# A change to a kernel

A Trainium2 kernel in Tile. Each change is traced through the code before it is run; then its result is given, and at the end why.

## The inputs

From the reference program:

~~~python
D_MODEL = 2048
BATCH = 1
SEQ = 256
DEPTH = 2
EXPAND = 2
D_INNER = EXPAND * D_MODEL
N_MIXERS = 2
N_GLA = (DEPTH + 1) // 2
N_RET = DEPTH // 2
EPS = 1e-6
GLA_HEADS = 4
GLA_DK = D_MODEL // 2
GLA_HEAD_K = GLA_DK // GLA_HEADS
GLA_HEAD_V = D_INNER // GLA_HEADS
GLA_GATE_RANK = 16
GLA_GATE_TEMP = 16.0
GLA_CHUNK = 64
RET_HEADS = 8
RET_DK = D_MODEL
RET_HEAD_K = RET_DK // RET_HEADS
RET_HEAD_V = D_INNER // RET_HEADS
RET_CHUNK = 64
ROPE_BASE = 10000.0
kernel_name = "hybrid_gla_retnet_trunk"
_drawn_inputs = setup_inputs
def setup_inputs(seed: int = 0) -> dict:
    key = jax.random.key(seed)
    ks = jax.random.split(key, 16)
    nrm = lambda k, shape, fan_in: jax.random.normal(k, shape, jnp.float32) * fan_in ** -0.5
    x = jax.random.normal(ks[0], (BATCH, SEQ, D_MODEL), jnp.float32)
    offsets = jax.random.randint(ks[1], (BATCH, 1), 0, 1024, dtype=jnp.int32)
    positions = offsets + jnp.arange(SEQ, dtype=jnp.int32)[None, :]
    gla_in = 2 * GLA_DK + 2 * D_INNER
    ret_in = 2 * RET_DK + 2 * D_INNER
    return {
        "x": x,
        "positions": positions,
        "gla_norm": 1.0 + 0.02 * jax.random.normal(ks[2], (N_GLA, D_MODEL), jnp.float32),
        "gla_w_in": nrm(ks[3], (N_GLA, D_MODEL, gla_in), D_MODEL),
        "gla_w_a1": nrm(ks[4], (N_GLA, D_MODEL, GLA_GATE_RANK), D_MODEL),
        "gla_w_a2": nrm(ks[5], (N_GLA, GLA_GATE_RANK, GLA_DK), GLA_GATE_RANK),
        "gla_b_a": 0.1 * jax.random.normal(ks[6], (N_GLA, GLA_DK), jnp.float32),
        "gla_head_g": 1.0 + 0.02 * jax.random.normal(ks[7], (N_GLA, D_INNER), jnp.float32),
        "gla_w_out": nrm(ks[8], (N_GLA, D_INNER, D_MODEL), D_INNER),
        "ret_norm": 1.0 + 0.02 * jax.random.normal(ks[9], (N_RET, D_MODEL), jnp.float32),
        "ret_w_in": nrm(ks[10], (N_RET, D_MODEL, ret_in), D_MODEL),
        "ret_gn_g": 1.0 + 0.02 * jax.random.normal(ks[11], (N_RET, D_INNER), jnp.float32),
        "ret_gn_b": 0.02 * jax.random.normal(ks[12], (N_RET, D_INNER), jnp.float32),
        "ret_w_out": nrm(ks[13], (N_RET, D_INNER, D_MODEL), D_INNER),
        "final_norm": 1.0 + 0.02 * jax.random.normal(ks[14], (D_MODEL,), jnp.float32),
    }
def setup_inputs(seed=0):
    import zlib
    import numpy as np
    out = dict(_drawn_inputs(seed))
    spreads = {}
    factors = {'gla_head_g': 4.294,
     'ret_norm': 2.983,
     'ret_gn_g': 6.26,
     'ret_gn_b': 6.318,
     'final_norm': 2.78}
    for name, (base, spread) in spreads.items():
        noise = np.random.default_rng([zlib.crc32(name.encode()), seed]).standard_normal(out[name].shape)
        drawn = base * np.exp(spread * noise) if base else spread * noise
        out[name] = __import__('jax').numpy.asarray(drawn.astype(out[name].dtype))
    for name, factor in factors.items():
        out[name] = (out[name] * factor).astype(out[name].dtype)
    return out
~~~

## The kernel

This version passes the check below. Parts that the changes do not touch are left out, as marked.

~~~python
from collections import deque
from contextlib import ExitStack
import numpy as np
import concourse.bass as bass
import concourse.tile as tile
from concourse import mybir
from concourse._compat import with_exitstack
F32 = mybir.dt.float32
F32R = mybir.dt.float32r
BF16 = mybir.dt.bfloat16
I32 = mybir.dt.int32
AF = mybir.ActivationFunctionType
ALU = mybir.AluOpType
P = 128
SEQ = 256
D = 2048
EPS = 1e-6
NKT = D // P
GW = 512
SUB = 2
NSUB = NKT // SUB
QK = 4
LOOK = 3
DMA_LOOK = 6
NRAW = 8
GLA_H, RET_H, HK = 4, 8, 256
LEVELS = [1, 2, 4, 8, 16, 32, 64]
SCALE = 1.0 / 16.0
TWO_PI = 2.0 * np.pi
def _two_pi_pieces(count):
    whole = 6283185307179586476925286766559005768394
    unit = 10**39
    out, taken = [], 0
    for i in range(count):
        shift = 5 + 8 * i
        upto = whole * 2**shift // unit
        out.append(float(upto - taken * 2**8 if i else upto) / 2.0**shift)
        taken = upto
    return out
MAGIC = 1.5 * 2.0**23
PI_F32 = float(np.nextafter(np.float32(np.pi), np.float32(0)))
S_GN, S_HG, S_RN, S_BA, S_IF = 0, 16, 48, 64, 72
S_N = 73
S_HEAD = 16
WARM = 10
SPARE = {"lc": ("ao", "rqk", "rv", "rg", "ro"), "qk": ("ao", "ro")}
def _spare(load):
    return [NRAW + n for n, kinds in enumerate(SPARE.values()) if load[0][0] in kinds]
def _plan():
    loads, subs = [], []
    def load(gid, j):
        loads.append((gid, j))
        return len(loads) - 1
    def use(c, pre=None, post=()):
        subs.append((c, pre, post))
    def plain(gid, js=range(NSUB)):
        for j in js:
            use(load(gid, j))
    def pair(g, v, q=None, order=None):
        order = (order or UNIT).split()
        x = [load(g, 0), load(g, 1)] if order[0] == "P1" else []
        z = []
        later = max(("P3", "P6"), key=order.index)
        for n, tok in enumerate(order):
            kind, i = tok[0], tok[1:]
            if kind in "qvg":
                plain({"q": q, "v": v, "g": g}[kind], [int(i)])
            elif tok == "z":
                z += [load(v, 2), load(v, 3)]
            elif tok == "P2":
                plain(g, [2, 3])
            else:
                if tok == "P1" and not x:
                    x += [load(g, 0), load(g, 1)]
                for j in range(2):
                    post = []
                    if tok == later:
                        post.append((z[j], (v, j)))
                    if tok == "P1":
                        post.append((x[j], (v, j)))
                    if tok == "P6":
                        post.append((x[j], (g, 2 + j)))
                    use(z[j] if tok in ("P3", "P7") else x[j], z[j] if tok == "P6" else None, post)
    def out_cols_of(name, half, cut, joint):
        for c in (0, 2):
            cols = [(name, half, c + n) for n in range(2)]
            if joint[c // 2]:
                pair(cols[1], cols[0])
                continue
            late = [range(NSUB)] if c or not cut else [range(cut), range(cut, NSUB)]
            for js in late:
                for x in cols:
                    plain(x, js)
    for half in range(2):
        for h in (2 * half, 2 * half + 1):
            plain(("aqk", h))
            for g in (2 * h, 2 * h + 1):
                if g in JOINT["a"]:
                    pair(("ag", g), ("av", g))
                else:
                    plain(("av", g))
                    plain(("ag", g))
        out_cols_of("ao", half, 0, JOINT["ao", half])
    for half in range(2):
        for h in range(4 * half, 4 * half + 4):
            pair(("rg", h), ("rv", h), ("rqk", h), ret_order(h))
        if half == 0:
            out_cols_of("ro", half, CUT, JOINT["ro", half])
    col = [("ro", 1, c) for c in range(4)]
    plain(col[0], range(CUT))
    plain(col[3], range(HEAD))
    plain(col[0], range(CUT, NSUB))
    pair(col[2], col[1])
    plain(col[3], range(HEAD, NSUB))
    places = {k: n for n, k in enumerate(loads)}
    for _, _, post in subs:
        for _, k in post:
            places.setdefault(k, len(places))
    last = {}
    for i, (c, pre, post) in enumerate(subs):
        last[c] = i
        if pre is not None:
            last[pre] = max(last.get(pre, i), i)
    free = [-1 - n for n in range(NRAW)] + [-1] * len(SPARE)
    buf = []
    for c in range(len(loads)):
        b = min([*range(NRAW), *_spare(loads[c])], key=lambda n: free[n])
        buf.append(b)
        free[b] = last[c]
    return loads, subs, places, last, buf
UNIT = "P1 v4 z P3 v5 P5 v6 P6 P2 v7 P7 g4 g5 P8 g6 g7"
MIXED = "q0 q1 P1 q2 q3 q4 z P5 q5 P6 q6 q7 P2 P3 v4 v5 v6 P7 v7 g4 g5 P8 g6 g7"
WHOLE = " ".join(f"q{j}" for j in range(NSUB)) + " " + UNIT
def ret_order(h):
    return MIXED if h % 4 else WHOLE
CUT = 6
HEAD = 4
EARLY = 2
JOINT = {
    "a": (5, 7),
    ("ao", 0): (True, True),
    ("ao", 1): (False, True),
    ("ro", 0): (False, True),
    ("ro", 1): (False, False),
}
@with_exitstack
def kernel_body(
    ctx: ExitStack,
    tc: tile.TileContext,
    w_all: bass.AP,
    x_head: bass.AP,
    x_t: bass.AP,
    x_n: bass.AP,
    positions: bass.AP,
    smalls: bass.AP,
    w_a1: bass.AP,
    w_a2: bass.AP,
    gn_g: bass.AP,
    gn_b: bass.AP,
    final_norm: bass.AP,
    ident_in: bass.AP,
    mask_in: bass.AP,
    dmat: bass.AP,
    out: bass.AP,
):
    nc = tc.nc
    pool = lambda name, bufs, **kw: ctx.enter_context(tc.tile_pool(name=name, bufs=bufs, **kw))
    one = pool("one", 1)
    rs_p = pool("rs", 1)
    raw_p = pool("raw", 1)
    hi_p = pool("hi", 4)
    lo_p = pool("lo", 4)
    v_p = pool("v", 2)
    o_p = pool("o", 2)
    sg_p = pool("sg", 2)
    t4_p = pool("t4", 4)
    sc_p = pool("sc", 1)
    gn_p = pool("gn", 3)
    st_p = pool("st", 4)
    psum = bass.MemoryType.PSUM
    acc_p = pool("acc", 1, space=psum)
    lev_p = pool("lev", 2, space=psum)
    mis_p = pool("mis", 2, space=psum)
    dram_p = pool("dram", 1, space=bass.MemoryType.DRAM)
    mm = nc.tensor.matmul
    keep = tc.keep_in_program_order
    def const(shape, name, dtype=F32):
        return one.tile(shape, dtype, tag=name, name=name)
    loads, subs, places, last_use, bufs = _plan()
    raws, splits = {}, {}
    emitted = {"raw": 0, "sub": 0}
    held = {}
    added = set()
    slots = deque(range(4))
    cur = {}
    last0 = len(subs) - (NSUB - HEAD)
    def acc(n, name, shape=(P, GW), which=None):
        out = []
        for i in range(n):
            k = slots[0] if which is None else which[i]
            if which is None:
                slots.rotate(-1)
            out.append(acc_p.tile(list(shape), F32, tag=f"acc{k}", name=f"{name}{i}"))
        return out
    def block(key):
        return w_all[places[key]].rearrange("p (k n) -> p k n", n=GW)
    def emit_raw(parts=1):
        c = emitted["raw"]
        if bufs[c] < NRAW:
            t = raw_p.tile([P, SUB, GW], F32, tag=f"raw{bufs[c]}", name=f"raw{c}")
        else:
            t = t4_p.tile([P, SUB, GW], F32, tag=list(SPARE)[bufs[c] - NRAW], name=f"raw{c}", bufs=1)
        src = block(loads[c])
        step = SUB // parts
        raws[c] = t
        held[bufs[c]] = c
        emitted["raw"] += 1
        def load(k, n=1):
            sl = slice(k * step, (k + n) * step)
            nc.sync.dma_start(t[:, sl, :], src[:, sl, :])
        if parts > 1:
            return load
        load(0)
    def emit_raws(c):
        c = cur["load"] = max(c, cur.get("load", 0))
        while emitted["raw"] < len(loads):
            n = emitted["raw"]
            h = held.get(bufs[n])
            if n > c and (n > c + DMA_LOOK + len(_spare(loads[n])) or (h is not None and last_use[h] >= emitted["sub"])):
                break
            emit_raw()
    def split_tiles(i):
        if i < last0:
            hi = hi_p.tile([P, SUB, GW], F32R, tag="hi", name=f"hi{i}")
            lo = lo_p.tile([P, SUB, GW], F32R, tag="lo", name=f"lo{i}")
            return hi, lo
        j = i - last0
        hi = xhl[:, j * SUB : (j + 1) * SUB].rearrange("p k a t -> p k (a t)")
        return hi, t4_p.tile([P, SUB, GW], F32R, tag="t4", name=f"tail{j}")
    def emit_split(pieces=1, between=None):
        i = emitted["sub"]
        c, pre, post = subs[i]
        emit_raws(c)
        src = raws[c]
        for n in range(i + 1, min(i + 1 + EARLY, len(subs))):
            at, by = subs[n][:2]
            if by is not None and n not in added:
                added.add(n)
                nc.vector.tensor_tensor(raws[at], raws[at], raws[by], ALU.add)
        hi, lo = split_tiles(i)
        step = SUB // pieces
        for k in range(pieces):
            sl = slice(k * step, (k + 1) * step)
            a = nc.scalar.activation(hi[:, sl], src[:, sl], AF.Copy)
            b = nc.vector.tensor_tensor(lo[:, sl], src[:, sl], hi[:, sl].bitcast(F32), ALU.subtract)
            if i >= last0 - 4:
                keep(a)
                keep(b)
            if i == 0:
                first(a, b)
                if k == 0:
                    between()
        splits[i] = (hi, lo)
        emitted["sub"] += 1
        for n, key in post:
            nc.gpsimd.dma_start(raws[n], block(key), accum_op=ALU.add)
        emit_raws(c)
    state = {"sub": 0}
    side = deque()
    def advance(n=1):
        for _ in range(n):
            while side:
                try:
                    next(side[0])
                    break
                except StopIteration:
                    side.popleft()
    def drain_side():
        while side:
            advance()
    def next_weights():
        i = state["sub"]
        while emitted["sub"] <= min(i + LOOK, len(subs) - 1):
            emit_split(2 if emitted["sub"] == 1 else 1)
        state["sub"] += 1
        return splits.pop(i)
    def mm3(ps, lhs, kt, t, hi, lo, q, begin=0, end=NKT):
        xh = lhs[:, kt, 0, t * P : (t + 1) * P]
        xl = lhs[:, kt, 1, t * P : (t + 1) * P]
        pin = keep if begin else lambda x: x
        onto = {"skip_group_check": True} if begin else {}
        pin(mm(ps, xh, hi[:, q, :], start=kt == 0, stop=False, **onto))
        pin(mm(ps, xh, lo[:, q, :], start=False, stop=False, **onto))
        pin(mm(ps, xl, hi[:, q, :], start=False, stop=kt == end - 1, **onto))
    def group_x(lhs, name, hook=None, deadline=None):
        ps = acc(2, f"{name}_ps")
        steps_x(ps, lhs, range(NSUB), hook, deadline)
        return ps
    def steps_x(ps, lhs, js, hook=None, deadline=None, end=NSUB):
        for j in js:
            if j == deadline:
                drain_side()
            hi, lo = next_weights()
            for q in range(SUB):
                for t in range(2):
                    mm3(ps[t], lhs, j * SUB + q, t, hi, lo, q, end=end * SUB)
            if hook is not None:
                hook(j)
            advance()
    def step_w(rhs, ps, j, given=True, early=False):
        hi, lo = next_weights()
        last = j == NSUB - 1
        pieces = lambda q, p: [(q, p + c, w) for w in (1, 0) for c in range(2)]
        if early:
            order = [(q, c, w) for q in range(SUB) for w in (1, 0) for c in range(4)]
        elif last or (j == 0 and given):
            order = [x for p in (0, 2) for q in range(SUB) for x in pieces(q, p)]
        else:
            order = [x for q in range(SUB) for p in (0, 2) for x in pieces(q, p)]
        if last:
            order = [x for x in order if x[0] < SUB - 1 or x[1] > 1]
            tail = [(SUB - 1, c, w) for w in (0, 1) for c in range(2)]
            at = SUB * 2
            order[at:at] = tail
            order[-4:] = order[-2:] + order[-4:-2]
        for n, (q, c, w) in enumerate(order):
            kt = j * SUB + q
            part = (hi if w else lo)[:, q, c * P : (c + 1) * P]
            if w:
                x = mm(ps[c], part, rhs[:, kt, :, :], start=kt == 0, stop=kt == NKT - 1)
            else:
                x = mm(ps[c][:, 0, :], part, rhs[:, kt, 0, :], start=False, stop=False)
            if n or early:
                keep(x)
    def group_w(rhs, name, extra=None, ps=None):
        given = ps is not None
        ps = ps or acc(4, f"{name}_ps", (P, 2, SEQ))
        for j in range(NSUB):
            step_w(rhs, ps, j, given, j < 3 and extra is not None and not given)
            if extra is not None:
                extra(j)
            advance()
        return ps
    def evac_w(ps, dst, name):
        tmp = t4_p.tile([P, 4, SEQ], F32, tag="t4", name=f"{name}_h2")
        with tc.high_priority():
            for c in range(4):
                nc.scalar.activation(tmp[:, c, :], ps[c][:, 1, :], AF.Copy)
                halves = lambda a: a.rearrange("p (z t) -> p z t", z=2)
                to = dst[:, c // 2, :].rearrange("p (z k t) -> p z k t", z=2, k=2)[:, :, c % 2, :]
                nc.vector.tensor_tensor(to, halves(ps[c][:, 0, :]), halves(tmp[:, c, :]), ALU.add)
    begun, closed = set(), set()
    def three(ps, xh, xl, hi, lo, q, stop):
        start, again = id(ps) not in begun, {"skip_group_check": id(ps) in closed}
        begun.add(id(ps))
        pin = keep if cur.get("pin") else lambda x: x
        pin(mm(ps, xh, hi[:, q, :], start=start, stop=False, **again))
        pin(mm(ps, xh, lo[:, q, :], start=False, stop=False, **again))
        pin(mm(ps, xl, hi[:, q, :], start=False, stop=stop, **again))
        if stop:
            closed.add(id(ps))
    def product(ps, left, stop=False):
        for j in range(2):
            hi, lo = next_weights()
            for q in range(SUB):
                k = j * SUB + q
                three(ps, left(k, 0), left(k, 1), hi, lo, q, stop and k == QK - 1)
    def direct(lhs, ps, j, stop=False):
        hi, lo = next_weights()
        for t in range(2):
            cols = slice(t * P, (t + 1) * P)
            for q in range(SUB):
                kt = j * SUB + q
                three(ps[t], lhs[:, kt, 0, cols], lhs[:, kt, 1, cols], hi, lo, q, stop and q == SUB - 1)
    def sums_in_rs(name):
        s = rs_p.tile([P, 4, QK, 2, P], F32R, tag="rs", name=name)
        cur["s_whole"] = s
        return lambda n: s[:, 2 * n : 2 * n + 2]
    def sums_in_v(name):
        return lambda n: v_p.tile([P, 2, QK, 2, P], F32R, tag="v", name=f"{name}{n}")
    def make_sums(lhs, name, where):
# ... lines 382 to 384 left out
        y = [t4_p.tile([P, QK, SEQ], F32, tag="t4", name=f"{name}_y{i}") for i in range(2)]
# ... lines 386 to 390 left out
        f = [t4_p.tile([P, 2, QK, P], F32, tag="t4", name=f"{name}_f{i}") for i in range(2)]
# ... lines 392 to 406 left out
    def keep_sums(name):
        kept = dram_p.tile([P, 4 * QK * 2 * P], F32R, tag=name, name=f"{name}_kept")
        keep(nc.gpsimd.dma_start(kept, cur["s_whole"].rearrange("p i k a t -> p (i k a t)")))
        cur["kept"] = kept
    def reload_sums(name):
        room = sums_in_rs(name)
        cur["s"] = [room(i // 2)[:, i % 2] for i in range(4)]
        s = cur["s_whole"]
        nc.gpsimd.dma_start(s.rearrange("p i k a t -> p (i k a t)"), cur["kept"])
    def get_resid(name):
        r = rs_p.tile([P, 2, D], F32, tag="rs", name=name)
        nc.gpsimd.dma_start(r, cur["resid_at"])
        cur["resid"] = r
    def put_resid(name):
        at = dram_p.tile([P, 2, D], F32, tag=name, name=name)
        nc.scalar.dma_start(at, cur["resid"])
        cur["resid_at"] = at
    def rsqrt(y, m, n, name):
        s = st_p.tile([P, 4, n], F32, tag="nw", name=f"{name}_nw")
        a, b = s[:, 0, :], s[:, 1, :]
        nc.vector.tensor_scalar(a.bitcast(I32), m.bitcast(I32), 1, None, ALU.logical_shift_right)
        nc.vector.tensor_scalar(b.bitcast(I32), a.bitcast(I32), -1, 0x5F3759DF, ALU.mult, ALU.add)
        for it in range(3):
            nc.vector.scalar_tensor_tensor(a, b, -0.5, m, ALU.mult, ALU.mult)
            nc.vector.tensor_tensor(a, a, b, ALU.mult)
            nc.vector.scalar_tensor_tensor(y if it == 2 else b, a, 1.5, b, ALU.add, ALU.mult)
    def split_scaled(dst, src, scale):
        nc.scalar.activation(dst[:, 0], src, AF.Copy, scale=scale)
        nc.vector.scalar_tensor_tensor(
            dst[:, 1], src, scale, dst[:, 0].bitcast(F32), ALU.mult, ALU.subtract
        )
    sm = const([P, 96], "smalls")[:, 0:S_N]
    ident = const([P, P], "ident")
    cur["resid"] = rs_p.tile([P, 2, D], F32, tag="rs", name="resid")
# ... lines 441 to 447 left out
    mask_t = gn_p.tile([P, 8, P], BF16, tag="gn", name="mask")
    pat = const([P, 512], "pat", BF16)
    warm = sg_p.tile([P, 2, GW], F32, tag="sg", name="warm")[:, 0, 0:P]
    nc.gpsimd.memset(warm, 0.0)
    warm_ps = mis_p.tile([P, GW], F32, tag="mis", name="warm_ps")
    for _ in range(WARM):
        keep(mm(warm_ps[:, 0:P], warm, warm, start=True, stop=True))
    lnone = const([P, 2], "lnone")
    nc.gpsimd.memset(lnone, 1.0)
# ... lines 457 to 460 left out
    def load_xt(c):
        t = t4_p.tile([P, 4, SEQ], F32, tag="t4", name=f"xt{c}")
        xts[c] = t
        def load(lo, hi, eng=nc.sync):
            eng.dma_start(t[:, lo:hi, :], x_t[:, c * 4 + lo : c * 4 + hi, :])
        return load
    def first(*ins):
        for x in ins:
            tc.stamp_issue_order_token(x.ins, "first")
    def make_xhl(kt):
        src, g = xts[kt // 4][:, kt % 4, :], head[:, kt : kt + 1]
        if kt > 0:
            a = nc.scalar.activation(xhl[:, kt, 0], src, AF.Copy, scale=g)
        else:
            a = nc.vector.tensor_scalar(xhl[:, kt, 0], src, g, None, ALU.mult)
        b = nc.vector.scalar_tensor_tensor(
            xhl[:, kt, 1], src, g, xhl[:, kt, 0].bitcast(F32), ALU.mult, ALU.subtract
        )
        if kt < 8:
            first(a, b)
    head = v_p.tile([P, 4 * GW], F32, tag="v", name="head")[:, 0 : S_HEAD + 4 * SEQ]
    xts[0] = head[:, S_HEAD : S_HEAD + 4 * SEQ].rearrange("p (k t) -> p k t", t=SEQ)
    def load_head(eng, lo, hi):
        at = slice(lo and S_HEAD + lo * SEQ, S_HEAD + hi * SEQ)
        eng.dma_start(head[:, at], x_head[:, at])
    load_head(nc.scalar, 0, 1)
    w0 = emit_raw(2)
# ... lines 488 to 495 left out
    wa1_src = t4_p.tile([P, NKT, 16], F32, tag="qk", name="wa1_src", bufs=1)
# ... lines 497 to 501 left out
    wa1 = t4_p.tile([P, NKT, 48], F32R, tag="lc", name="wa1", bufs=1)
# ... lines 503 to 510 left out
    def token_norm(r, name, ts=slice(0, 2)):
        n = ts.stop - ts.start
        m = st_p.tile([P, n], F32, tag="m", name=f"{name}_m")
        ss = st_p.tile([P, n], F32, tag="ss", name=f"{name}_ss")
        nc.vector.tensor_reduce(ss, ssum[:, ts, :], mybir.AxisListType.X, ALU.add)
        nc.vector.tensor_scalar(m, ss, 1.0 / D, EPS, ALU.mult, ALU.add)
        rsqrt(r[:, 0, ts], m, n, name)
    def square_sum(t, c):
        junk = sg_p.tile([P, GW], F32, tag="sg", name="sqj")
        return nc.scalar.activation(
            junk, cur["resid"][:, t, c * GW : (c + 1) * GW], AF.Square, accum_out=ssum[:, t, c : c + 1]
        )
    zs = sc_p.tile([80, SEQ], F32R, tag="dm", name="zs", bufs=1)
    nc.gpsimd.memset(zs.bitcast(F32), 0.0)
    zps = mis_p.tile([48, 2, SEQ], F32, tag="mis", name="zps")
    def first_group(j):
# ... lines 527 to 540 left out
        if j == 6:
            keep(nc.sync.dma_start(ident, ident_in))
            wr = t4_p.tile([80, 2, GW], F32, tag="t4", name="wa2_src")
# ... lines 544 to 548 left out
            for hh in range(2):
                t = gn_p.tile([80, GW], F32R, tag="gn", name=f"wa2_{hh}")
# ... lines 551 to 561 left out
    def gate_low_rank():
# ... lines 563 to 572 left out
        za = t4_p.tile([16, 4, SEQ], F32, tag="t4", name="za")
# ... lines 574 to 577 left out
        dg = t4_p.tile([P, 2, P], F32, tag="t4", name="dg")
# ... lines 579 to 581 left out
        rb = mis_p.tile([16, SEQ], F32, tag="mis", name="rb")
        for t in range(2):
            mm(rb[:, t * P : (t + 1) * P], ones, dg[:, t, :], start=True, stop=True)
        zt = za[:, 3, :]
        nc.vector.tensor_tensor(zt, rb, za[:, 2, :], ALU.mult)
# ... lines 587 to 590 left out
    def v_evac(ps, r2, name):
        v = v_p.tile([P, 2, 2, GW], F32R, tag="v", name=name)
        for t in range(2):
            nc.scalar.activation(v[:, t, 0, :], ps[t], AF.Copy, scale=r2[:, t : t + 1])
            nc.vector.scalar_tensor_tensor(
                v[:, t, 1, :], ps[t], r2[:, t : t + 1], v[:, t, 0, :].bitcast(F32), ALU.mult, ALU.subtract
            )
        return v
    def g_evac(ps, r, name):
        sg = sg_p.tile([P, 2, GW], F32, tag="sg", name=name)
        for t in range(2):
            keep(nc.scalar.activation(sg[:, t, :], ps[t], AF.Silu, scale=r[:, t : t + 1]))
        return sg
    def o_mms(sc, v, ps):
        for t in range(2):
            steps = [(0, 0)] if t == 0 else [(0, 1), (1, 2)]
            for n, (s, blk) in enumerate(steps):
                ah = sc[:, 0, blk * P : (blk + 1) * P]
                al = sc[:, 1, blk * P : (blk + 1) * P]
                end = n == len(steps) - 1
                mm(ps[t], ah, v[:, s, 0, :], start=n == 0, stop=False)
                mm(ps[t], ah, v[:, s, 1, :], start=False, stop=False)
                mm(ps[t], al, v[:, s, 0, :], start=False, stop=end)
    def transpose_out(src, kt0, scale0, dst, name):
        for half in range(2):
            tp = mis_p.tile([P, 2, SEQ], F32, tag="mis", name=f"{name}_tp{half}")
# ... lines 617 to 622 left out
            kt = kt0 + half * 2
            with tc.high_priority():
                if scale0 is None:
                    two = dst[:, kt : kt + 2]
# ... lines 627 to 633 left out
    def split_scores(sc32, sc):
        nc.scalar.activation(sc[:, 0, :], sc32, AF.Copy)
        nc.vector.tensor_tensor(sc[:, 1, :], sc32, sc[:, 0, :].bitcast(F32), ALU.subtract)
    def gla_decay(h, box):
        lc = t4_p.tile([P, 2, 512], F32, tag="lc", name=f"lc{h}", bufs=1)
        tot = st_p.tile([P, 4, 2], F32, tag="tot", name=f"tot{h}")
        yp = mis_p.tile([P, 2, SEQ], F32, tag="mis", name=f"y{h}")
        for kt in range(2):
            col = (h % 2) * HK + kt * P
            mm(yp[:, kt, :], wa2[h // 2][:, col : col + P], zs, start=True, stop=True)
        yield
        t = t4_p.tile([P, 2, 512], F32, tag="t4", name=f"ya{h}")
        for kt in range(2):
            b = sm[:, S_BA + 2 * h + kt : S_BA + 2 * h + kt + 1]
            for part, func in enumerate((AF.Identity, AF.Abs)):
                dst = t[:, part, :].rearrange("p (z k t) -> p z k t", z=2, k=2)[:, :, kt, :]
                nc.scalar.activation(dst, yp[:, kt, :].rearrange("p (z t) -> p z t", z=2), func, bias=b)
        keep(nc.scalar.preload_act_table_set("natural_log_exp_and_others"))
        keep(nc.scalar.activation(t[:, 1, :], t[:, 1, :], AF.Exp, scale=-1.0))
        yield
# ... lines 654 to 661 left out
    def gla_scores(h, box):
        lc, qk, tot = box["lc"], box["qk"], box["tot"]
        ls, c = lc[:, 0, :], lc[:, 1, :]
        q, k = qk[:, 0, :], qk[:, 1, :]
        ps = [lev_p.tile([P, 4, P], F32, tag="lev", name=f"lv{h}_{t}") for t in range(2)]
        diag = mis_p.tile([P, 2, P], F32, tag="mis", name=f"dg{h}")
        s32 = sc_p.tile([P, 3, P], F32, tag="s32", name=f"s32_{h}", bufs=1)
        tt = nc.vector.tensor_tensor
        def pair_mm(o, w):
            for kt in range(2):
                mm(o, w[:, 1, kt * P : (kt + 1) * P], w[:, 1, SEQ + kt * P : SEQ + (kt + 1) * P],
                   start=kt == 0, stop=kt == 1)
        qkp = t4_p.tile([P, 2, 512], F32R, tag="t4", name=f"qkp{h}")
        qk32 = t4_p.tile([P, 512], F32, tag="t4", name=f"qk32_{h}")
# ... lines 676 to 678 left out
        def diag_mm():
            for kt in range(2):
                for part in range(2):
                    src = qkp[:, part].rearrange("p (z k t) -> p z k t", z=2, k=2)[:, :, kt, :]
                    mm(diag, ones_r, src, start=kt + part == 0, stop=kt + part == 2)
        def at(a, start, *dims):
            return bass.AP(a.tensor, a.offset + start, [a.ap[0], *[list(d) for d in dims]])
        todo = [diag_mm]
        for li, B in enumerate(LEVELS):
            n = P // B
            w = t4_p.tile([P, 2, 512], F32, tag="t4", name=f"w{h}_{li}")
# ... lines 690 to 696 left out
            else:
                end = st_p.tile([P, 2, 1], F32, tag="ref", name=f"ref{h}")
# ... lines 699 to 711 left out
        w = t4_p.tile([P, 2, 512], F32, tag="t4", name=f"w{h}_x")
# ... lines 713 to 722 left out
        sc = sc_p.tile([P, 2, 384], F32R, tag="sc", name=f"sc{h}")
        m = t4_p.tile([P, 8, P], F32, tag="t4", name=f"m{h}")
# ... lines 725 to 739 left out
    def gla_head(h):
# ... lines 741 to 744 left out
        if h > 0:
            banks = acc(2, f"gqk{h}_ps", (P, 2, SEQ))
            banks += [lev_p.tile([P, 2, SEQ], F32, tag="lev", name=f"gqk{h}_ps{c}") for c in (2, 3)]
        ps = group_w(xhl, f"gqk{h}", None if h else first_group, banks)
        drain_side()
        def scores():
            yield from gla_scores(h, hw)
        qk = t4_p.tile([P, 2, 2 * SEQ], F32, tag="qk", name=f"qk{h}", bufs=1)
# ... lines 753 to 764 left out
        sso = st_p.tile([P, 2, 2], F32, tag="sso", name=f"sso{h}")
        def o_part(gi):
# ... lines 767 to 769 left out
            po = [mis_p.tile([P, GW], F32, tag="mis", name=f"go{g}_ps{t}") for t in range(2)]
            o_mms(hw["sc"], vs[gi], po)
            o = o_p.tile([P, 2, GW], F32, tag="o", name=f"go{g}")
            with tc.high_priority():
                for t in range(2):
                    nc.scalar.activation(o[:, t, :], po[t], AF.Copy, scale=r[:, t : t + 1])
# ... lines 776 to 779 left out
        def og_part(gj):
            g = 2 * h + gj
            if gj == 0:
                yield
                m = st_p.tile([P, 2], F32, tag="m", name=f"hm{h}")
                hr = st_p.tile([P, 2], F32, tag="hr", name=f"hr{h}")
                with tc.high_priority():
                    nc.vector.tensor_tensor(m, sso[:, :, 0], sso[:, :, 1], ALU.add)
                    nc.vector.tensor_scalar(m, m, 1.0 / 1024.0, EPS, ALU.mult, ALU.add)
# ... lines 789 to 791 left out
            o, sg, hr = os_[gj], sgs[gj], hw["hr"]
            with tc.high_priority():
                for t in range(2):
                    nc.vector.scalar_tensor_tensor(
# ... lines 796 to 805 left out
        def joint_turn(tok):
            if tok == "v4":
                o_part(0)
            elif tok == "g5":
                o_part(1)
            else:
                advance()
        for gi in range(2):
            g = 2 * h + gi
            if g in JOINT["a"]:
                v = v_p.tile([P, 2, 2, GW], F32R, tag="v", name=f"gv{g}")
                sg = sg_p.tile([P, 2, GW], F32, tag="sg", name=f"gsg{g}")
                o = o_p.tile([P, 2, GW], F32, tag="o", name=f"ge{g}")
# ... lines 819 to 826 left out
            def v_hook(j):
                if h > 0 and gi == 1 and j == 1:
                    o_part(0)
                if h == 1 and gi == 1 and j > 1:
                    if j == 2:
                        cur["making"] = make_sums(ogt, "osum", sums_in_v)
                    if j < 6:
                        next(cur["making"])
            def g_hook(j):
                if h == 0 and gi == 1 and j == 5:
                    o_part(0)
                if gi == 1 and j == (6 if h == 0 else 2):
                    o_part(1)
                if gi == 1 and h == 1 and j == 3:
                    next(cur["making"])
# ... lines 842 to 848 left out
            sgs.append(g_evac(group_x(xhl, f"gg{g}", g_hook), r, f"gsg{g}"))
        if 2 * h + 1 not in JOINT["a"]:
            drain_side()
        side.append(og_part(1))
    def out_cols(c, ps, t, first, final):
        dst = cur["resid"][:, t, c * GW : (c + 1) * GW]
        nc.vector.tensor_tensor(dst, ps, dst, ALU.add)
        if not first:
            square_sum(t, c)
        if final:
            nc.vector.tensor_tensor(dst, dst, fns[c], ALU.mult)
    fns = {}
    def out_transposes(c):
        return transpose_out(
            lambda t, j: cur["resid"][:, t, c * GW + j * P : c * GW + (j + 1) * P],
            4 * c,
            S_RN + 4 * c,
            xhl,
            f"xt2_{c}",
        )
    def tail_banks(t):
        w = GW // 2 if t else GW
        ps = acc(2, f"tail_ps{t}", (P, w), which=[2, 3]) if t else acc(1, f"tail_ps{t}", which=[1])
        for n, p in enumerate(ps):
            keep(nc.scalar.activation(p, cur["resid"][:, t, 3 * GW + n * w : 3 * GW + (n + 1) * w], AF.Copy))
        return ps
    def out_pair(c, first, name, final=False):
        lhs, s = ogt, cur["s"]
        B, A, C, V1 = acc(4, f"{name}e{c}_ps", which=list(slots))
        slots.rotate(-2)
        onward = not (first or final)
        P5 = lev_p.tile([P, GW], F32, tag="lev", name=f"{name}e{c}_p5")
        plain = lambda kt0, t: lambda k, a: lhs[:, kt0 + k, a, t * P : (t + 1) * P]
        summed = lambda i: lambda k, a: s[i][:, k, a, :]
        u3 = t4_p.tile([P, 2, GW], F32, tag="t4", name=f"{name}e{c}_u3")[:, 0, :]
        def join(col, t, src, op=ALU.add):
            dst = cur["resid"][:, t, col * GW : (col + 1) * GW]
            if op == ALU.add:
                keep(nc.vector.tensor_tensor(dst, src, dst, ALU.add))
            else:
                keep(nc.vector.tensor_tensor(dst, dst, src, ALU.subtract))
        held_back = []
        def whole(col, t, now=False):
            if final and col == c and not now:
                held_back.append((col, t))
                return
            if not first:
                a = square_sum(t, col)
            if final:
                keep(a)
                dst = cur["resid"][:, t, col * GW : (col + 1) * GW]
                keep(nc.vector.tensor_tensor(dst, dst, fns[col], ALU.mult))
        late = deque([out_transposes(c)] if onward else [])
        def turn():
            advance()
            if late:
                next(late[0], None)
        g = c + 1
        cur["pin"] = final
        product(A, plain(0, 0), stop=True)
        advance()
        direct(lhs, (C, V1), 4)
# ... lines 911 to 915 left out
        drain_side()
        product(P5, summed(1), stop=True)
        direct(lhs, (C, V1), 6)
        for t in range(2):
            join(c, t, P5)
        product(A, summed(2), stop=True)
        product(B, plain(4, 0))
        join(c, 0, A, ALU.subtract)
        direct(lhs, (C, V1), 7, stop=True)
        product(A, summed(3), stop=True)
        with tc.high_priority():
            keep(nc.scalar.activation(u3, A, AF.Copy))
        join(c, 0, C)
# ... lines 929 to 943 left out
        for col, t in held_back:
            whole(col, t, True)
        direct(lhs, (B, A), 7, stop=True)
        join(g, 0, B)
        whole(g, 0)
# ... lines 949 to 956 left out
    def norm_row(c):
        fns[c] = gn_p.tile([P, GW], F32, tag="gn", name=f"fn{c}")
        nc.gpsimd.dma_start(fns[c], final_norm[c * GW : (c + 1) * GW].partition_broadcast(P))
    def out_last(name):
# ... lines 961 to 973 left out
        for t in range(2):
            out_cols(0, ps[t], t, False, True)
        norm_row(3)
        slots.rotate(-1)
        out_pair(1, False, name, True)
    def out_half(first, final, name, cut=0, hook=None, joint=(False, False)):
        pend = {}
        for c in range(4):
# ... lines 982 to 985 left out
            if cut and c == 0:
                if True:
                    for i in range(2):
                        pend[i] = acc(2, f"{name}{i}_ps")
# ... lines 990 to 994 left out
            for t in range(2):
                out_cols(c, ps[t], t, first, final)
            if first or final:
                continue
            side.append(out_transposes(c))
            if joint[1] and c == 0:
                side.append(make_sums(ogt, "osum", sums_in_v))
    def rsqrt_col(y, sq, rest, name):
        s = st_p.tile([P, 4], F32, tag="nw", name=f"{name}_nw")
        a, b, h, hr = s[:, 0:1], s[:, 1:2], s[:, 2:3], s[:, 3:4]
        nc.vector.tensor_scalar(hr, rest, -0.5, None, ALU.mult)
        nc.scalar.activation(a, sq, AF.Ln, scale=1.0 / D, bias=rest)
        nc.vector.tensor_scalar(h, sq, -0.5 / D, hr, ALU.mult, ALU.add)
        nc.scalar.activation(b, a, AF.Exp, scale=-0.5)
        nc.vector.tensor_scalar(a, b, h, b, ALU.mult, ALU.mult)
        nc.vector.tensor_scalar(y, a, 1.5, b, ALU.add, ALU.mult)
    def out_tail():
# ... lines 1012 to 1014 left out
        banks = [cur["tail0"], tail_banks(1)]
        keep(nc.scalar.preload_act_table_set("natural_log_exp_and_others"))
        for t in range(2):
            pre = st_p.tile([P, 4], F32, tag="pre", name=f"pre{t}")
# ... lines 1019 to 1035 left out
            sq = st_p.tile([P, 2], F32, tag="sq", name=f"sq{t}")
            last = o_p.tile([P, 2, GW], F32, tag="o", name=f"last{t}")[:, 0, :]
            for n in range(2):
                at = slice(n * half, (n + 1) * half)
                src = ps[n] if t else ps[0][:, at]
                junk = sg_p.tile([P, half], F32, tag="sg", name="sqj")
# ... lines 1042 to 1053 left out
            ):
# ... lines 1055 to 1057 left out
                else:
                    nc.scalar.activation(src, src, AF.Copy, scale=rf)
                eng = nc.scalar if which == "s" else nc.sync
                eng.dma_start(out[t * P : (t + 1) * P, piece], src)
    def rotary_tables():
        pi = t4_p.tile([P, 4, SEQ], F32, tag="t4", name="ang")
        ang, u1, u0 = pi[:, 1, :], pi[:, 2, :], pi[:, 3, :]
        ii = t4_p.tile([P, SEQ], I32, tag="t4", name="pos")
# ... lines 1066 to 1104 left out
    def ret_tasks(h, qk, r, r2, box):
        tt = lambda *x: keep(nc.vector.tensor_tensor(*x))
        a = t4_p.tile([P, 4, SEQ], F32, tag="t4", name=f"ra{h}")
        b = t4_p.tile([P, 4, SEQ], F32, tag="t4", name=f"rb{h}")
# ... lines 1109 to 1111 left out
        dm = sc_p.tile([P, 384], F32, tag="dm", name=f"dm{h}", bufs=1)
# ... lines 1113 to 1116 left out
        gg = gn_p.tile([P, GW], F32, tag="gn", name=f"gg{h}")
        gb = gn_p.tile([P, GW], F32, tag="gn", name=f"gb{h}")
# ... lines 1119 to 1124 left out
        qs = t4_p.tile([P, 2, 2, SEQ], F32R, tag="t4", name=f"rqs{h}")
        ks = t4_p.tile([P, 2, 2, P], F32R, tag="t4", name=f"rks{h}")
# ... lines 1127 to 1129 left out
        ps = mis_p.tile([P, 384], F32, tag="mis", name=f"rs{h}")
# ... lines 1131 to 1137 left out
        s32 = sc_p.tile([P, 384], F32, tag="s32", name=f"rs32_{h}", bufs=1)
        sc = sc_p.tile([P, 2, 384], F32R, tag="sc", name=f"rsc{h}")
        with tc.high_priority():
            tt(s32, ps, dm, ALU.mult)
            split_scores(s32, sc)
        yield
        po = [mis_p.tile([P, GW], F32, tag="mis", name=f"ro{h}_ps{t}") for t in range(2)]
        o_mms(sc, box["v"], po)
        o = o_p.tile([P, 2, GW], F32, tag="o", name=f"ro{h}")
        mv = st_p.tile([P, 2, 2], F32, tag="mv", name=f"mv{h}")
        with tc.high_priority():
            for t in range(2):
                nc.scalar.activation(o[:, t, :], po[t], AF.Copy, accum_out=mv[:, 0, t : t + 1])
# ... lines 1151 to 1154 left out
        yield
        with tc.high_priority():
            for t in range(2):
                keep(nc.vector.scalar_tensor_tensor(o[:, t, :], o[:, t, :], mv[:, 0, t : t + 1], gg, ALU.add, ALU.mult))
        yield
        m = st_p.tile([P, 2], F32, tag="m", name=f"rm{h}")
        hr = st_p.tile([P, 2], F32, tag="hr", name=f"ra_{h}")
        with tc.high_priority():
            tt(m, mv[:, 1, :], r2, ALU.mult)
            nc.vector.tensor_scalar(m, m, 1.0 / GW, EPS, ALU.mult, ALU.add)
            rsqrt(hr, m, 2, f"rh{h}")
            tt(hr, hr, r, ALU.mult)
        yield
        with tc.high_priority():
            for t in range(2):
                keep(nc.vector.scalar_tensor_tensor(o[:, t, :], o[:, t, :], hr[:, t : t + 1], gb, ALU.mult, ALU.add))
        yield
        with tc.high_priority():
            for t in range(2):
                tt(o[:, t, :], o[:, t, :], box["sg"][:, t, :], ALU.mult)
# ... lines 1175 to 1179 left out
    def step(n=1):
        for _ in range(n):
            if tasks:
                try:
                    next(tasks[0])
                except StopIteration:
                    tasks.popleft()
    def ret_head(h):
        lhs = xhl
        mixed = h % 4 != 0
        at = (2, 3, 0, 1) if h < 4 else (0, 1, 2, 3)
        q_ps = [acc(1, f"rqk{h}_ps{c}", (P, 2, SEQ), [at[c + 2]])[0] for c in range(2)]
        q_ps += [lev_p.tile([P, 2, SEQ], F32, tag="lev", name=f"rqk{h}_ps{c}") for c in (2, 3)]
        if not mixed:
            q_ps = q_ps[2:] + q_ps[:2]
        r, r2 = r2_[:, 0, :], r2_[:, 1, :]
        box = {}
        def qk_done():
            if h == 0:
                token_norm(r2_, "n2")
                nc.vector.tensor_tensor(r2_[:, 1, :], r2_[:, 0, :], r2_[:, 0, :], ALU.mult)
            qk = t4_p.tile([P, 4, SEQ], F32, tag="qk", name=f"rqk{h}", bufs=1)
            tmp = t4_p.tile([P, 4, SEQ], F32, tag="t4", name=f"rqk{h}_h2")
            for c in range(4):
                nc.scalar.activation(tmp[:, c, :], q_ps[c][:, 1, :], AF.Copy)
                nc.vector.tensor_tensor(qk[:, c, :], q_ps[c][:, 0, :], tmp[:, c, :], ALU.add)
            box["qk"] = qk
        def q_step(j):
            step_w(lhs, q_ps, j)
            if j == NSUB - 1:
                qk_done()
        def tile_of(key, pool_, shape, dtype, name):
            def get():
                if key not in box:
                    box[key] = pool_.tile(shape, dtype, tag=key, name=name)
                return box[key]
            return get
# ... lines 1217 to 1222 left out
        def turn(tok):
# ... lines 1224 to 1228 left out
                    tasks.append(ret_tasks(h, box["qk"], r, r2, box))
            elif n < drain:
                if tok != "q7":
                    step()
            elif mixed:
                if tok not in ("P7", "g4", "g5"):
                    step()
            elif tok == "P8":
                tasks.append(ret_tasks(h, box["qk"], r, r2, box))
            elif tok in ("g6", "g7"):
                step()
        def banks(n):
            if n not in box:
                box[n] = acc(1, f"re{h}_ps{n}", which=[at[n]])[0]
            return box[n]
        values_and_gates(lhs, order, banks, v, sg, o, r, r2, turn, q_step)
    def values_and_gates(lhs, order, banks, v, sg, o, r, r2, turn, q_step=None):
        if not callable(banks):
            banks = banks.__getitem__
        A, B, C, V1 = (lambda n=n: banks(n) for n in range(4))
        plain = lambda kt0, t: lambda k, a: lhs[:, kt0 + k, a, t * P : (t + 1) * P]
        summed = lambda i: lambda k, a: cur["s"][i][:, k, a, :]
        tt = nc.vector.tensor_tensor
        copy = lambda dst, ps: nc.scalar.activation(dst, ps, AF.Copy)
        done = set()
        def v_split(t):
            sc = r2[:, t : t + 1]
            keep(nc.scalar.activation(v()[:, t, 0, :], o()[:, t, :], AF.Copy, scale=sc))
            keep(nc.vector.scalar_tensor_tensor(
                v()[:, t, 1, :], o()[:, t, :], sc, v()[:, t, 0, :].bitcast(F32), ALU.mult, ALU.subtract
            ))
        def g_done(t):
            src = A()
            if t == 0:
                tt(sg()[:, 0, :], B(), sg()[:, 0, :], ALU.add)
                src = sg()[:, 0, :]
            nc.scalar.activation(sg()[:, t, :], src, AF.Silu, scale=r[:, t : t + 1])
        products = {
            "P1": lambda: product(A(), plain(0, 0), stop=True),
            "P2": lambda: product(B(), plain(4, 0)),
            "P3": lambda: product(C(), summed(0)),
            "P5": lambda: product(B(), summed(1), stop=True),
            "P6": lambda: product(A(), summed(2), stop=True),
            "P7": lambda: product(A(), summed(3), stop=True),
            "P8": lambda: product(A(), plain(4, 1)),
        }
        for tok in order.split():
            kind, last = tok[0], tok[1:] == str(NSUB - 1)
            if tok == "z":
                continue
            if kind == "q":
                q_step(int(tok[1:]))
            elif kind == "P":
                products[tok]()
            else:
                direct(lhs, (C(), V1()) if kind == "v" else (B(), A()), int(tok[1:]), stop=last)
            done.add(tok)
            if tok == "P1":
                copy(sg()[:, 0, :], A())
            elif tok == "P5":
                copy(o()[:, 1, :], B())
                begun.discard(id(B()))
                closed.discard(id(B()))
            elif tok == "P6":
                copy(o()[:, 0, :], A())
                tt(o()[:, 0, :], o()[:, 1, :], o()[:, 0, :], ALU.subtract)
            elif tok == "P7":
                copy(sg()[:, 1, :], A())
                tt(o()[:, 1, :], o()[:, 1, :], sg()[:, 1, :], ALU.subtract)
            if tok in ("v7", "P7"):
                if tok == "v7":
                    tt(o()[:, 0, :], C(), o()[:, 0, :], ALU.add)
                    v_split(0)
                if {"v7", "P7"} <= done:
                    tt(o()[:, 1, :], V1(), o()[:, 1, :], ALU.add)
                    v_split(1)
            if tok == "g7":
                for t in range(2):
                    g_done(t)
            turn(tok)
        begun.clear()
        closed.clear()
    def out_steps(i, j):
        step()
    for h in range(2):
        gla_head(h)
    slots = deque((2, 3, 0, 1))
    out_half(True, False, "ga", joint=JOINT["ao", 0])
    slots = deque((2, 3, 0, 1))
    put_resid("resid_x")
    for h in range(2, 4):
        gla_head(h)
    get_resid("gb_resid")
    slots = deque((2, 3, 0, 1))
    out_half(False, False, "gb", joint=JOINT["ao", 1])
    put_resid("resid_g")
    if True:
        tasks.append(make_sums(xhl, "sums", sums_in_rs))
        for h in range(4):
            if h == 1:
                keep_sums("sums")
            ret_head(h)
    slots = deque((0, 1, 2, 3))
    tasks.append(make_sums(ogt, "rsum", sums_in_v))
    out_half(True, False, "ra", CUT, out_steps, JOINT["ro", 0])
    put_resid("resid_r")
    if True:
        reload_sums("sums2")
        for h in range(4, 8):
            ret_head(h)
    slots = deque((2, 3, 0, 1))
    tasks.append(make_sums(ogt, "rsum2", sums_in_v))
    out_last("rb")
    slots = deque((1, 2, 3, 0))
    out_tail()
def _constants():
    s = np.arange(P)
    mask = np.zeros((P, 8, P), np.float32)
    for li, B in enumerate(LEVELS):
        mask[:, li, :] = np.where(s[:, None] // B == s[None, :] // B, SCALE, 0.0)
    mask[:, 7, :] = np.eye(P) * SCALE
    mask = mask.astype(mybir.dt.np(BF16))
    log_gamma = np.log1p(-np.exp2(-5.0 - np.arange(RET_H, dtype=np.float32))).astype(np.float64)
    dm = np.zeros((RET_H, P, 384), np.float32)
    time = (np.arange(P), SEQ - 1 - np.arange(P))
    for b, (zs, zt) in enumerate([(0, 0), (0, 1), (1, 1)]):
        d = time[zt][None, :] - time[zs][:, None]
        val = np.exp(log_gamma[:, None, None] * np.maximum(d, 0)) * SCALE
        dm[:, :, b * P : (b + 1) * P] = np.where(d >= 0, val, 0.0)
    inv_freq = (np.float64(10000.0) ** (-(np.arange(P) / P))).astype(np.float32)
    return mask, np.eye(P, dtype=np.float32), dm, inv_freq[:, None]
def _cols(v):
    return np.ascontiguousarray(v.reshape(-1, P).T)
def _slots(a):
    return np.ascontiguousarray(np.concatenate([a[:P], a[P:][::-1]], axis=0))
def _layout(i):
    gw, go = i["gla_w_in"][0], i["gla_w_out"][0]
    rw, ro = i["ret_w_in"][0], i["ret_w_out"][0]
    groups = {}
    def add(key, a):
        groups[key] = a.reshape(NSUB, SUB, P, GW).transpose(0, 2, 1, 3).reshape(NSUB, P, SUB * GW)
    for h in range(GLA_H):
        add(("aqk", h), np.concatenate([gw[:, h * 256 : (h + 1) * 256], gw[:, 1024 + h * 256 : 1024 + (h + 1) * 256]], 1))
    for g in range(8):
        add(("av", g), gw[:, 2048 + g * GW : 2048 + (g + 1) * GW])
        add(("ag", g), gw[:, 6144 + g * GW : 6144 + (g + 1) * GW])
    for h in range(RET_H):
        add(("rqk", h), np.concatenate([rw[:, h * 256 : (h + 1) * 256], rw[:, 2048 + h * 256 : 2048 + (h + 1) * 256]], 1))
        add(("rv", h), rw[:, 4096 + h * GW : 4096 + (h + 1) * GW])
        add(("rg", h), rw[:, 8192 + h * GW : 8192 + (h + 1) * GW])
    for half in range(2):
        for c in range(4):
            rows, cols = slice(half * D, (half + 1) * D), slice(c * GW, (c + 1) * GW)
            add(("ao", half, c), go[rows, cols])
            add(("ro", half, c), ro[rows, cols])
    places = _plan()[2]
    w_all = np.empty((len(places), P, SUB * GW), np.float32)
    for (gid, j), n in places.items():
        w_all[n] = groups[gid][j]
    mask, ident, dm, inv_freq = _constants()
    wa1 = i["gla_w_a1"][0].reshape(NKT, P, 16).transpose(1, 0, 2)
    smalls = np.concatenate(
        [
            _cols(i["gla_norm"][0]),
            _cols(i["gla_head_g"][0]),
            _cols(i["ret_norm"][0]),
            _cols(i["gla_b_a"][0]),
            inv_freq,
        ],
        axis=1,
    )
    x = _slots(i["x"][0])
    x_t = x.T.reshape(NKT, P, SEQ).transpose(1, 0, 2)
    x_head = np.concatenate([_cols(i["gla_norm"][0]), x_t[:, 0:4].reshape(P, 4 * SEQ)], axis=1)
    return {
        "w_all": w_all,
        "x_head": x_head,
        "x_t": np.ascontiguousarray(x_t),
        "x_n": np.ascontiguousarray(x.reshape(2, P, D).transpose(1, 0, 2)),
        "positions": _slots(i["positions"][0]),
        "smalls": np.ascontiguousarray(smalls),
        "w_a1": np.ascontiguousarray(wa1),
        "w_a2": np.ascontiguousarray(i["gla_w_a2"][0]),
        "gn_g": np.ascontiguousarray(i["ret_gn_g"][0]),
        "gn_b": np.ascontiguousarray(i["ret_gn_b"][0]),
        "final_norm": np.ascontiguousarray(i["final_norm"]),
        "ident": ident,
        "mask": mask,
        "dmat": dm,
    }
def kernel(**inputs):
    import concourse.bacc as bacc
    from concourse.bass_utils import run_bass_kernel_spmd as run
    laid = _layout({k: np.asarray(v) for k, v in inputs.items()})
    nc = bacc.Bacc("TRN2", target_bir_lowering=False, num_devices=1, dynamic_dma_scratch_size=4096)
    arrays, args = {}, []
    for name, a in laid.items():
        arrays[f"in_{name}"] = a
        args.append(nc.dram_tensor(f"in_{name}", a.shape, mybir.dt.from_np(a.dtype), kind="ExternalInput").ap())
    args.append(nc.dram_tensor("out_0", (SEQ, D), F32, kind="ExternalOutput").ap())
    with tile.TileContext(nc, schedule_with_timeline_sim=True) as tc:
        kernel_body(tc, *args)
    r = run(nc, [arrays], core_ids=[0])
    return _slots(r.results[0]["out_0"]).reshape(1, SEQ, D)
~~~

## The check

Each version is built for the chip and then run in the instruction-level simulator with its race detector on. The run must end, and the outputs must be finite and agree with the reference within bounds. A version can fail by a data race, a semaphore race, a deadlock, NaN or inf, wrong values, a read of memory that it has not written, or a refusal by the build. The simulator fills memory that was never written with NaN and refuses most reads of bytes that still belong to an earlier tile. Tile gives a tile its slot at its first write; tiles of one tag take their slots in the order in which the code first writes them, while other ready work may be reordered; a deadlock over slots is found when the kernel is built.

## Change 1, to the kernel above

~~~diff
--- before.py
+++ after.py
@@ -1426,7 +1426,7 @@
         arrays[f"in_{name}"] = a
         args.append(nc.dram_tensor(f"in_{name}", a.shape, mybir.dt.from_np(a.dtype), kind="ExternalInput").ap())
     args.append(nc.dram_tensor("out_0", (SEQ, D), F32, kind="ExternalOutput").ap())
-    with tile.TileContext(nc, schedule_with_timeline_sim=True) as tc:
+    with tile.TileContext(nc, schedule_with_timeline_sim=True, linearize=True) as tc:
         kernel_body(tc, *args)
     r = run(nc, [arrays], core_ids=[0])
     return _slots(r.results[0]["out_0"]).reshape(1, SEQ, D)
~~~

### Trace

1. The diff has one hunk, in `kernel()`: the context becomes `tile.TileContext(nc, schedule_with_timeline_sim=True, linearize=True)`. No line of `kernel_body` changes, so no shape, index, pool tag, bank choice or operand is altered. By its name the flag holds the schedule to the order of the code. What can differ is the order of issue, the waits Tile places, and the moments at which slots are handed out.

2. Data dependencies. Is any value read earlier in the code than it is written, so that only reordering made it right? Tile records read-after-write, write-after-read and write-after-write from the order of the code, so a legal reordering preserves the meaning of that order. `mm(..., start=kt == 0)` and `begun`/`closed` are also evaluated while tracing. Values and PSUM accumulation therefore follow one meaning under either schedule.

3. The main question is slots. A code-order schedule stalls if a tile's first write precedes, in the code, the last access of the tile whose slot it needs. The reordering scheduler could pull such an access forward; a linear one cannot. Each small pool needs this test.

4. `hi`/`lo`, 4 slots. `next_weights` emits while `emitted["sub"] <= min(i + LOOK, ...)` with LOOK=3. At i=0 splits 0..3 fill four slots. At i=1 split 4 needs slot 0, and the matmuls of split 0 were written before that second call. A middle trip i=100 emits split 103 after the matmuls of 99. From `last0` on, `split_tiles` uses `xhl` and "t4", so these pools simply empty.

5. `raw`, 8 slots of one buffer each plus two spares. `emit_raws` breaks when `last_use[h] >= emitted["sub"]` for n > c, so a prefetch is written only after the last split reading the previous holder. For n <= c the load is forced, with no held test. Could that overrun? `_plan` numbers loads in the order of the code and `last` includes `pre`; the buffer chosen is the one with the smallest `free[n]`. With at most a few sums kept (x0, x1, z0, z1 in `pair`) among 8, the chosen holder's last use lies before the new load's use. The accumulating DMA `nc.gpsimd.dma_start(raws[n], ...)` comes after the split that frees the old contents, and the early add `raws[at] += raws[by]` stays ahead of its split.

6. Spares "lc" and "qk". ("lc": ao, rqk, rv, rg, ro; "qk": ao, ro.) `held` does not know `lc{h}` or `qk{h}`. Head 1's scores must be written before `o_part(0)` at j == 1 of its second value group, while ao loads run at most 6+2 ahead of the current one; a whole gate group of 8 subs follows. For head 3, group 7 is joint and `o_part(0)` falls at "v4", with many subs of the pair left. The final reads inside `gla_scores` are partly left out; the visible distances leave room.

7. `v`, 2 slots. In head 1, v2 is consumed by `o_part(0)` at j == 1; `make_sums(..., sums_in_v)` starts at j == 2 and takes one slot; v3 takes the other; `o_part(1)` at g j == 2 consumes v3, and `next(cur["making"])` at j == 3 takes the second sums tile. That order closes exactly in the code, without help from reordering. In retention, `tasks.append(make_sums(...))` queues behind the last head's tasks.

8. `sg`, 2 slots: `sgs` holds two, and `drain_side()` after the next head's `group_w` finishes `og_part(1)` before new gates are written. `gn`, 3 slots: `norm_row(3)` comes after `out_cols(0, ...)` has read `fns[0]`.

9. PSUM. Each `acc` tag has one slot. In a mixed head q uses at[2] and at[3]; P1 and P5 to P6 use A and B, and C is first written at P3, after q7 and `qk_done`. `lev` tiles of `rqk` are evacuated there as well. `mis`, 2 slots: `po` takes both and `o_mms` is followed by its evacuation in the same turn.

10. "t4", 4 slots, is the tightest. `ret_tasks` takes a, b, qs, ks; `make_sums` takes y0, y1, f0, f1. `u3` in the final `out_pair` and tail0..tail3 take slots too. The generator bodies and `turn`'s drain count are partly left out, so full interleavings cannot be counted.

11. `keep` and the `first` token ask for orders already present in the code, so they add no opposite edge that the printed lines show. More ordering adds no race.

12. Forecast: the riskiest point is slot turnover in "t4" and the spare tags; the printed turnover, best seen in step 7, closes in code order. The version is expected to pass more slowly, with a slot deadlock as the remaining risk.

Verdict before the run: it passes the check (chance of passing: 77 in 100).

### Result

The version deadlocked.

~~~text
DeadlockException: Deadlock detected!
Tile raw302_7954 (needed by I-7955, InstDMACopy from kernel.py::220) is waiting for a slot of tag 'qk' of pool 't4' (bufs=1); all of that tag's slots are held by rqk3_7902.
If the tiles on a line above must be live at the same time, raise bufs= for their tag or give some of them another tag.
  line 1429, in kernel: with tile.TileContext(nc, schedule_with_timeline_sim=True, linearize=True) as tc:
~~~

## Trying a fix

The message: raw302, a DMA load, needs tag `qk` of "t4" (one slot), still held by rqk3. Counting `_plan`: 108 loads through ao half 0, 106 through ao half 1, then 4 x 22 for retention heads, so load 302 is the first ro block. Two spares let it go 8 ahead, at load 294, head 3's v4. LOOK=3 splits v4 during P2's second sub, just after `qk_done`. `held` knows only raw tiles, so nothing waits for the remaining readers in `ret_tasks`, likely later steps; `linearize=True` forbids pulling them forward. Step 6 tested only GLA heads. A repair can keep ro loads off `qk`; head 7 before ro half 1 has the same pattern. Dropping "ro" from that spare covers both; "lc" has no retention-head tile.

~~~diff
--- before.py
+++ after.py
@@ -44,5 +44,5 @@
 S_HEAD = 16
 WARM = 10
-SPARE = {"lc": ("ao", "rqk", "rv", "rg", "ro"), "qk": ("ao", "ro")}
+SPARE = {"lc": ("ao", "rqk", "rv", "rg", "ro"), "qk": ("ao",)}
 def _spare(load):
     return [NRAW + n for n, kinds in enumerate(SPARE.values()) if load[0][0] in kinds]
~~~

No ro load can now wait on rqk3 or rqk7. Its prefetch bound falls from 8 to 7 and it rotates over nine buffers, as the retention pairs already do; `places` and the weight layout stay unchanged, and no space is added. The linear order is kept. The remaining risk is a later slot deadlock that this one hid, in "t4", "gn" or "v" around `out_half`, `out_last` and the tail, where several lines are left out. Chance of passing: 66 in 100.

The patched version passed the check.

The patched version passed, so this deadlock is cured and no later one shows in the linear order. It keeps the flag and gives up one prefetch slot for `ro` loads. That `rqk3`'s remaining readers stand in later steps of `ret_tasks` rested on left-out lines. The `rqk7` case was not run by itself. A guard in `emit_raws` that also knew `rqk{h}` was another place to mend. The patched version was not run on a chip.

## Why change 1 failed

The rule, from the message and the flag: under `linearize=True` nothing later in the code passes a waiting instruction. A load whose slot is freed only by readers written after it therefore waits for ever.

In the kernel before the change, the same early `nc.sync.dma_start` merely waited for the slot while those readers went ahead.

On a chip. The build stops while the instructions are being ordered, so no program exists and nothing reaches a chip.

The trace in hindsight. Step 6 went wrong. It noted that "`held` does not know `lc{h}` or `qk{h}`" and that `ro` loads take "qk", then tested only the GLA heads and ended with "the visible distances leave room". `rqk{h}`, which `ret_head` puts in the same one-slot tag, was never tested against the `ro` loads.

The comparison was within reach. Head 1 was safe because its first `ao` load, 80, cannot be written before c = 72, the first weights of its last gate group. Their split is emitted at j == 5 of the value group before it, after `o_part(0)` at j == 1. In head 3 of retention no such distance exists: the first `ro` load may be written during "P2", while `ret_tasks` still steps alongside the later tokens.

Step 12 named the spare tags as a remaining risk but rested the pass on step 7, which concerns another pool. The other part of its risk, "t4", did not come true: the patched version was built in the same linear order and passed.

To carry over. When a change forces code order on a Tile kernel, check each prefetch that shares a slot with another kind of tile: compute the earliest place at which the code emits it, and test whether the other tile's last reader stands before that place. A guard such as `held` covers only the tiles it records.
